# A change to a kernel

A Trainium2 kernel in Tile. Each change is traced through the code before it is run; then its result is given, and at the end why.

## The inputs

From the reference program:

~~~python
D_MODEL = 1024
BATCH = 1
SEQ = 4096
DEPTH = 1
DEC_BATCH = 1
DEC_SEQ = 2048
PAST_LEN = 128
HEAD_DIM = 64
ATTN_HEADS = 8
ATTN_KV_HEADS = 2
ATTN_GROUP = ATTN_HEADS // ATTN_KV_HEADS
ATTN_WIDTH = ATTN_HEADS * HEAD_DIM
ATTN_KV_WIDTH = ATTN_KV_HEADS * HEAD_DIM
WINDOW = 128
BLOCK = 128
REL_BUCKETS = 32
REL_MAX_DIST = 128
DN_HEADS = 4
DN_KEY_DIM = 64
DN_VAL_DIM = 64
DN_QK_WIDTH = DN_HEADS * DN_KEY_DIM
DN_WIDTH = DN_HEADS * DN_VAL_DIM
DN_CONV = 5
DN_CONV_DIM = 2 * DN_QK_WIDTH + DN_WIDTH
DN_CHUNK = 64
MEM_TOKENS = 256
MEM_HEADS = 4
MEM_WIDTH = MEM_HEADS * HEAD_DIM
MIX_WIDTH = ATTN_WIDTH + DN_WIDTH + MEM_WIDTH
IN_SPLITS = (ATTN_WIDTH, ATTN_KV_WIDTH, ATTN_KV_WIDTH, ATTN_WIDTH,
             DN_QK_WIDTH, DN_QK_WIDTH, DN_WIDTH, DN_WIDTH, 2 * DN_HEADS, 2 * DN_HEADS,
             MEM_WIDTH, MEM_WIDTH)
IN_WIDTH = 2 * ATTN_WIDTH + 2 * ATTN_KV_WIDTH + 2 * DN_QK_WIDTH + 2 * DN_WIDTH + 4 * DN_HEADS + 2 * MEM_WIDTH
LN_EPS = 1e-5
~~~

The reference program's inputs, by name, type and shape:

~~~text
x_prompt: float32 [1, 4096, 1024]
x_sample: float32 [1, 2048, 1024]
mem_prompt: float32 [1, 256, 1024]
mem_sample: float32 [1, 256, 1024]
ln_in_g: float32 [1024]
ln_in_b: float32 [1024]
rel_bias: float32 [32, 8]
w_in: float32 [1, 1024, 2832]
attn_sink: float32 [1, 8]
dn_conv: float32 [1, 5, 768]
dn_A_log: float32 [1, 2, 4]
dn_dt_bias: float32 [1, 2, 4]
dn_norm_g: float32 [1, 64]
w_mem_kv: float32 [1, 1024, 512]
w_out: float32 [1, 1024, 1024]
ln_g: float32 [1, 1024]
ln_b: float32 [1, 1024]
~~~

## The kernel

This version passes the check below. Parts that the changes do not touch are left out, as marked.

~~~python
import heapq
import math
from contextlib import ExitStack
import concourse.bass as bass
import concourse.tile as tile
from concourse import mybir
from concourse._compat import with_exitstack
F32 = mybir.dt.float32
F16 = mybir.dt.float16
BF16 = mybir.dt.bfloat16
I32 = mybir.dt.int32
AF = mybir.ActivationFunctionType
ALU = mybir.AluOpType
AX = mybir.AxisListType
PSUM = bass.MemoryType.PSUM
DRAM = bass.MemoryType.DRAM
P = 128
D = 1024
KB = D // P
# ... lines 20 to 23 left out
MT = 256
# ... lines 25 to 27 left out
ALPHA = 2.0 ** 0.25
LN_EPS = 1e-5
# ... lines 30 to 48 left out
class Plan:
# ... lines 50 to 58 left out
        self.rank = 0
        self.kept = []
        self.clear()
    def clear(self):
        self.ops = []
        self.acc = {}
        self.tile_seq = {}
        self.tile_key = {}
        self.held = self.kept
        self.kept = []
        for nm in self.held:
            self.claim(nm)
# ... lines 71 to 74 left out
    def keep(self, tiles):
        self.kept += [t.tensor.name for t in tiles]
    def engines(self):
        return [Queue(self, e) for e in ("DVE", "ACT", "POOL", "PE", "SP")]
    def pool(self, **kw):
        return Pool(self, self.tc.tile_pool(**kw), kw)
    @staticmethod
    def box(ap):
# ... lines 83 to 89 left out
        ps, pn = pat[0]
# ... lines 91 to 96 left out
        for _, k in list(ap.ap)[1:]:
            n *= k
        return n
    def cost(self, e, name, args, kw, outs, ins):
# ... lines 101 to 128 left out
        if e == "ACT":
            c = (52.0 if any(i.space == PSUM for i in ins) else 94.0) + 0.8333 * n
            c += 93.0 * sum(self.free(i) == 1 for i in ins)
            if "accum_out" in kw:
                c += 93.0
            return c
        if e == "POOL":
            if kw.get("op") == ALU.pow:
                return 298.0 + 165.0 * n
# ... lines 138 to 144 stand in the diff
        tot = es
        for _, k in o.ap:
            tot *= k
        if name == "dma_start_transpose":
            return 112.0 * tot / 32768.0
        run = []
        for a in (o, i):
            pat = [x for x in a.ap if x[1] > 1]
            w = es
            for st, k in reversed(pat):
                if st * es != w and (st != 1 or w != es):
                    break
                w *= k
            run.append(w)
        w = min(run)
        return tot / w / 16.0 * max(7.0, min(w, 512) / 22.5 * (2 if w < 512 else 1)) if w < 512 else tot / 360.0
    def add(self, e, name, args, kw):
        outs = [kw[k] for k in ("out", "accum_out") if isinstance(kw.get(k), bass.AP)]
# ... lines 163 to 166 left out
        ins = [a for a in pos if isinstance(a, bass.AP)]
# ... lines 168 to 213 left out
        tiles = sorted({a.tensor.name for a in outs + ins if a.tensor.name in self.tile_key})
        for nm in tiles:
            self.tile_key[nm][2] += 1
        self.ops.append(dict(e=e, name=name, args=args, kw=kw, deps=deps, tiles=tiles, rank=(self.rank + i, i),
                             cost=self.cost(e, name, args, kw, outs, ins),
                             dma=self.dma_hold(name, outs, ins) if e == "SP" else 0.0))
    def order(self):
# ... lines 221 to 228 left out
        live = {}
# ... lines 230 to 239 left out
        free_at = {e: 0.0 for e in self.eng}
# ... lines 241 to 249 left out
        def blocked(o):
            for nm in o["tiles"]:
                if nm not in allocated:
                    key, seq, _ = self.tile_key[nm]
                    if nxt.get(key, 0) != seq or live.get(key, 0) >= self.caps[key]:
                        return key
# ... lines 256 to 261 stand in the diff
        def why(i, e, now):
            c = []
            if e in last_on:
                c.append((free_at[e], "eng", last_on[e]))
            if i in dep_by:
                c.append((ready_at[i], "dep", dep_by[i]))
            if "park" in ops[i]:
                k = ops[i]["park"][1]
                if k in rel_by:
                    c.append((rel_by[k][0], "slot " + k[1], rel_by[k][1]))
# ... lines 272 to 282 left out
        now = 0.0
        while ev:
            now = ev[0][0]
            touched = set()
            while ev and ev[0][0] <= now:
                _, _, _, kind, x = heapq.heappop(ev)
# ... lines 289 to 300 left out
            while touched:
                e = touched.pop()
                h = heaps[e]
                while h and free_at[e] <= now:
                    _, i = heapq.heappop(h)
# ... lines 306 to 314 left out
                    o["why"] = why(i, e, now)
                    for nm in o["tiles"]:
                        if nm not in allocated:
# ... lines 318 to 321 left out
                            rel_by[key] = (now, i)
                            for y in parked.pop(key, []):
                                heapq.heappush(heaps[ops[y]["e"]], (ops[y]["rank"], y))
                                touched.add(ops[y]["e"])
                    out.append(i)
                    o["t"] = now
                    last_on[e] = i
                    c = o["cost"]
                    if e == "PE":
                        c *= ham(now, c)
# ... lines 332 to 339 stand in the diff
                    for k, lat in succ[i]:
                        t = now + 1.0 if lat < 0 else done + lat
                        if t >= ready_at[k]:
                            dep_by[k] = i
                        ready_at[k] = max(ready_at[k], t)
# ... lines 345 to 348 left out
                    for nm in o["tiles"]:
# ... lines 350 to 354 left out
        self.span = now
        return out
    def flush(self):
        if self.ops:
            with self.tc.manual_schedule():
                for i in self.order():
                    o = self.ops[i]
                    getattr(self.eng[o["e"]], o["name"])(*o["args"], **o["kw"])
        self.clear()
class Queue:
    def __init__(self, plan, e):
        self.plan, self.e = plan, e
    def __getattr__(self, name):
        return lambda *a, **k: self.plan.add(self.e, name, a, k)
class Pool:
    def __init__(self, plan, cm, kw):
        self.plan, self.cm, self.kw = plan, cm, kw
# ... lines 372 to 374 left out
    def __exit__(self, *a):
        self.plan.flush()
        return self.cm.__exit__(*a)
    def tile(self, shape, dtype, **k):
        t = self.p.tile(shape, dtype, **k)
        key = (id(self), k.get("tag") or k.get("name"))
        bufs = k.get("bufs") or self.kw.get("bufs", 1)
        if self.kw.get("space") != DRAM:
            self.plan.slot_of[t.tensor.name] = key
            self.plan.caps[key] = bufs
        return t
@with_exitstack
def encoder(ctx: ExitStack, tc: tile.TileContext, A, outs):
    nc = tc.nc
    plan = Plan(tc)
    V, S, G, T, Q = plan.engines()
# ... lines 391 to 394 left out
    NT = sum(lens)
    NP = NT // 2
    seq_of = [0] * lens[0] + [1] * lens[1]
# ... lines 398 to 400 left out
    def ctile(shape, dt, name):
        return const.tile(shape, dt, name=name, tag=name)
# ... lines 403 to 406 left out
    def sc1(name):
        nscal[0] += 1
        return scal[:, nscal[0] - 1:nscal[0]]
    ident = ctile([P, P], F16, "ident")
# ... lines 411 to 433 left out
    rowA = sc1("rowA")
    rowB = sc1("rowB")
# ... lines 436 to 438 left out
    nhalf = sc1("nhalf")
    V.memset(nhalf, -0.5)
    phalf = sc1("phalf")
    V.memset(phalf, 0.5)
    sp = ctx.enter_context(plan.pool(name="sp", bufs=2))
    def pow2(dst, src, num):
        t = sp.tile([P, 1], F32, tag="pw", name="pw")
        V.tensor_scalar(t, src, 1e-30, None, op0=ALU.max)
        V.tensor_scalar(t.bitcast(I32), t.bitcast(I32), 0x7F800000, None, op0=ALU.bitwise_and)
        V.reciprocal(t, t)
        V.tensor_scalar(t, t, 1.25 * num, None, op0=ALU.mult)
# ... lines 450 to 459 stand in the diff
    s_x = sc1("s_x")
    t0 = sp.tile([P, 2], F32, tag="t0", name="t0")
    V.tensor_reduce(t0[:, 0:1], grow, axis=AX.X, op=ALU.max, apply_absolute_value=True)
    V.tensor_reduce(t0[:, 1:2], brow, axis=AX.X, op=ALU.max, apply_absolute_value=True)
    V.tensor_tensor(nb_, t0[:, 0:1], t0[:, 1:2], op=ALU.add)
    V.tensor_scalar(nb_, nb_, 32.0, None, op0=ALU.mult)
    pow2(s_x, nb_, 2.0 ** 14)
    V.tensor_scalar(grow, grow, s_x, None, op0=ALU.mult)
    V.tensor_scalar(brow, brow, s_x, None, op0=ALU.mult)
    def stage_weights(pool, psp, c0, cols, o, dst, s_w, slots, extra=None):
        st = []
        for tag, size, bufs, parts in slots:
            x = pool.tile([P, size // 4], F32, tag=tag, name="stg", bufs=bufs)
            st += [x[:, i * cols:(i + 1) * cols] for i in range(parts)] if parts else [x[:, 0:min(cols, size // 4)]]
        views = []
        it = iter(st)
# ... lines 476 to 491 left out
        ps = [psp.tile([P, 512], F32, tag="pj", name="psn") for _ in range(2)]
        ne = 0 if extra is None else extra[2]
        for k in range(KB):
            sq = pool.tile([P, 1024], BF16, tag="acc", name="sq", bufs=3)
# ... lines 496 to 503 left out
        for k in range(KB):
            for v, f in views[k]:
                w = v.shape[1]
                S.activation(dst[:, 0, k, o + f:o + f + w], v, AF.Copy, scale=s_w)
                V.scalar_tensor_tensor(dst[:, 1, k, o + f:o + f + w], v, s_w, dst[:, 0, k, o + f:o + f + w],
                                       op0=ALU.mult, op1=ALU.subtract)
        yield
    def norm_to_scale(mx, s_w):
        n1 = sp.tile([P, 1], F32, tag="n1", name="n1")
        V.tensor_reduce(n1, mx, axis=AX.X, op=ALU.max)
        V.tensor_scalar(n1, n1, 1.05, 1e-30, op0=ALU.mult, op1=ALU.max)
        n2 = sp.tile([P, 1], F32, tag="n2", name="n2")
        G.tensor_tensor(n2, n1, phalf, op=ALU.pow)
        pow2(s_w, n2, 2.0 ** 13)
    C2 = 1280
    w2_d = dtile([P, 2, C2 // P, KB, P], F16, "w2_d")
    wo_d = dtile([P, 2, D // P, KB, P], F16, "wo_d")
    wm_d = dtile([P, 2, 4, KB, P], F16, "wm_d")
    s_w2, s_wo, s_wm = sc1("s_w2"), sc1("s_wo"), sc1("s_wm")
    def weight_units(pool, psp, wsrc, segs, dst, s_w, fac):
        chunks = [c0 + j for c0, w in segs for j in range(0, w, P)]
        mx = ctile([P, len(chunks)], F32, "wmx" + dst.tensor.name)
        sw = sc1("sw")
        units = []
        def load(c, q):
            x = pool.tile([P, 4, P], F32, tag="xw", name="xw", bufs=1)
            Q.dma_start(out=x, in_=wsrc[512 * q:512 * q + 512, c:c + P].rearrange("(k p) f -> p k f", p=P))
            return x
        def bound(i, c):
            sq = pool.tile([P, KB, P], BF16, tag="wst", name="sqw", bufs=1)
            for q in range(2):
                S.activation(sq[:, 4 * q:4 * q + 4], load(c, q), AF.Square)
            ps = psp.tile([P, 512], F32, tag="pw", name="psw", bufs=1)
            for k in range(KB):
                T.matmul(ps[:, 0:P], lhsT=onesb, rhs=sq[:, k], start=(k == 0), stop=(k == KB - 1))
            V.tensor_reduce(mx[:, i:i + 1], ps[:, 0:P], axis=AX.X, op=ALU.max)
        def scale():
            norm_to_scale(mx, s_w)
            V.tensor_scalar(sw, s_w, fac, None, op0=ALU.mult)
        def convert(i, c, q):
            x = load(c, q)
            hl = pool.tile([P, 2, 4, P], F16, tag="wst", name="hlw", bufs=1)
            split(None, hl[:, 0], hl[:, 1], x, scale=sw)
            Q.dma_start(out=dst[:, :, i, 4 * q:4 * q + 4], in_=hl)
        for i, c in enumerate(chunks):
            units.append(lambda i=i, c=c: bound(i, c))
        units.append(scale)
        for i, c in enumerate(chunks):
            for q in range(2):
                units.append(lambda i=i, c=c, q=q: convert(i, c, q))
        return units
    kmf_d = [dtile([P, 4, 2, MT], F16, f"kmf_d{s}") for s in range(2)]
    vmt_d = [dtile([P, 2, 2, 256], F16, f"vmt_d{s}") for s in range(2)]
    def memory_unit(pool, psp, m):
        s, tb = m // 2, m % 2
        kt = pool.tile([P, 4, 2, 2, 64], F16, tag="wst", name="kt", bufs=1)
        vt_ = pool.tile([P, 4, 256], F16, tag="xw", name="vtw", bufs=1)
        ps = psp.tile([P, 512], F32, tag="pw", name="psm", bufs=1)
        for a in range(2):
            xm = pool.tile([P, KB, P], F16, tag="wst", name="xm", bufs=1)
            Q.dma_start_transpose(out=xm, in_=xm_d[m][:, D * a:D * a + D])
            for c in range(4):
                for b in range(2 - a):
                    wm = pool.tile([P, KB, P], F16, tag="xw", name="wm", bufs=1)
# ... lines 568 to 575 left out
        kf_ = pool.tile([P, 8, P], F16, tag="xw", name="kfw", bufs=1)
        Q.dma_start_transpose(out=kf_, in_=kt.rearrange("p h a s d -> p (h a s d)"))
        Q.dma_start(out=kmf_d[s].rearrange("p h a m -> p (h a) m")[:, :, tb * P:(tb + 1) * P], in_=kf_)
        Q.dma_start(out=vmt_d[s][:, :, tb], in_=vt_[:, 0:2])
    xm_d = [dtile([P, 2 * D], F16, f"xm{t}") for t in range(4)]
    xhl_d = [dtile([P, 2 * D], F16, f"xhl{t}") for t in range(NT)]
# ... lines 582 to 590 left out
    def layer_norm_stats(pool, x, eps, tag):
        st = pool.tile([P, 2, 6], F32, tag=tag + "st", name="bst")
        for i in range(2):
            V.bn_stats(st[:, i, :], x[:, i * 512:(i + 1) * 512])
        return norm_scale(pool, st, eps, tag)
    def norm_scale(pool, st, eps, tag):
        mv = pool.tile([P, 2], F32, tag=tag + "mv", name="bmv")
        V.bn_aggr(mv, st.rearrange("p a b -> p (a b)"))
        rs = pool.tile([P, 2], F32, tag=tag + "rs", name="brs")
        V.tensor_scalar(mv[:, 1:2], mv[:, 1:2], eps, None, op0=ALU.add)
        G.tensor_tensor(rs[:, 0:1], mv[:, 1:2], nhalf, op=ALU.pow)
        V.scalar_tensor_tensor(rs[:, 1:2], mv[:, 0:1], -1.0, rs[:, 0:1], op0=ALU.mult, op1=ALU.mult)
        return rs
    def split(eng_hi, dst_h, dst_l, src, scale=None):
        if scale is None:
            S.activation(dst_h, src, AF.Copy)
            V.tensor_tensor(dst_l, src, dst_h, op=ALU.subtract)
        else:
            S.activation(dst_h, src, AF.Copy, scale=scale)
# ... lines 610 to 616 stand in the diff
        G.tensor_tensor(x, x, grow_in, op=ALU.mult)
        G.tensor_tensor(x, x, brow_in, op=ALU.add)
        hl = pool.tile([P, 2, D], F16, tag="xhl", name="xhl", bufs=1)
        split(None, hl[:, 0, :], hl[:, 1, :], x)
        flat = hl.rearrange("p a b -> p (a b)")
# ... lines 622 to 625 left out
    def mm3(out, stat, mov, start=True, stop=True):
        T.matmul(out, lhsT=stat[0], rhs=mov[0], start=start, stop=False)
        T.matmul(out, lhsT=stat[0], rhs=mov[1], start=False, stop=False)
        T.matmul(out, lhsT=stat[1], rhs=mov[0], start=False, stop=stop)
    NPAR = 2
    FR, NFR = "fr", 1
# ... lines 632 to 636 left out
    def dn_alloc(pool):
        for (nm, pr), shp in list(dstat.items()):
            dstat[nm, pr] = pool.tile(shp, F16, name=f"{nm}{pr}", tag=f"{nm}{pr}", bufs=1)
    def dn_static(dr):
        first = slice(0, 64) if dr == 0 else slice(64, 128)
        second = slice(64, 128) if dr == 0 else slice(0, 64)
        for s_ in dstat.values():
            V.memset(s_, 0.0)
        for pr in range(NPAR):
            for h in range(4):
                V.tensor_copy(dstat["b1", pr][second, h, :], ident[second, second])
        return first, second
    def dn_prep(pool, psp, dr, t):
        fm = pool.tile([P, 12, P], F16, tag="fm", name="fm", bufs=2)
        Q.dma_start_transpose(out=fm, in_=dst_d[t].rearrange("p h t s d -> p (h t s d)"))
# ... lines 652 to 662 left out
        T.matmul(psd3, lhsT=L, rhs=gu[:, 0], start=True, stop=False)
        T.matmul(psd3, lhsT=L, rhs=gu[:, 1], start=False, stop=False)
        T.matmul(psd3, lhsT=ident, rhs=M.unsqueeze(1).to_broadcast([P, 4, P]), start=False, stop=True)
# ... lines 666 to 669 left out
        for i, st in enumerate((U, L, ones16)):
# ... lines 671 to 699 left out
        Q.dma_start(out=vhl, in_=dv_d[d["t"]])
        d["v"] = vhl
        n32 = pool.tile([P, 2, 4, 64], F32, tag="n32", name="n32", bufs=2)
        Q.dma_start(out=n32, in_=dn_d[d["t"]])
# ... lines 704 to 709 left out
        Q.dma_start_transpose(out=kgfm, in_=kgtm.rearrange("p q h s d -> p (q h s d)"))
# ... lines 711 to 726 left out
        Q.dma_start(out=x, in_=nd.rearrange("b r p m -> p b r m"))
        Q.dma_start(out=a, in_=nd.unsqueeze(0).to_broadcast([4, nbk, 32, 4, 8]))
# ... lines 729 to 747 left out
        Q.dma_start(out=ud.rearrange("b r p m -> p b r m"), in_=x)
# ... lines 749 to 774 left out
        py = psy[:, 0:128].rearrange("p (h c) -> p h c", h=4)
# ... lines 776 to 797 left out
    scr_cur = [None]
# ... lines 799 to 804 left out
    def dn_chain(pool, psp, dr, d):
# ... lines 806 to 826 left out
        pb = psb[:, 0:256].rearrange("p (h d) -> p h d", h=4)
# ... lines 828 to 840 left out
        st = pool.tile([P, 4, 64], F32, tag="st_", name="st_", bufs=1)
        G.tensor_tensor(st, sf, eg[:, 2].unsqueeze(2).to_broadcast([P, 4, 64]), op=ALU.mult)
        sf2 = pool.tile([P, 4, 64], F32, tag="sf", name="sf", bufs=2)
        V.scalar_tensor_tensor(sf2, ps_, -(2.0 ** -10), st, op0=ALU.mult, op1=ALU.add)
        shl2 = pool.tile([P, 2, 4, 64], F16, tag="shl", name="shl", bufs=2)
        split(None, shl2[:, 0], shl2[:, 1], sf2)
        state["f"], state["hl"] = sf2, shl2
        pso = psp.tile([P, 512], F32, tag="dn", name="pso")
        po = pso[:, 0:256].rearrange("p (h d) -> p h d", h=4)
        for h in range(4):
            T.matmul(po[:, h], lhsT=kgfm[:, h], rhs=shl[:, 0, h], start=True, stop=False)
            T.matmul(po[:, h], lhsT=kgfm[:, h], rhs=shl[:, 1, h], start=False, stop=False)
            mm3(po[:, h], (phl[:, 0, h], phl[:, 1, h]), (rx[:, 0, h], rx[:, 1, h]), start=False)
        return psd_flat(po)
    def psd_flat(po):
# ... lines 856 to 865 stand in the diff
        src = seqs[seq_of[t]][0][pos_of[t] * P:(pos_of[t] + 1) * P, :]
        front(pa, src, xT_of[t // 2][:, :, t % 2, :], xhl_d[t])
    def front_pair(pp):
        xT_of[pp] = pa.tile([P, 16, 2, P], F16, tag="xT", name="xT", bufs=2)
        for tb in range(2):
            front_tile(2 * pp + tb)
    s_wf, s_wt = sc1("s_wf"), sc1("s_wt")
    stage_f = stage_weights(pa, pj, OFF_DQ, CF, CT, w1, s_wf,
                            [("apt", 3072, 3, 0)] * 3 + [("aphl", 3072, 2, 0)] * 2 + [("lg", 3088, 3, 0)] * 3)
    xT_of[0] = pa.tile([P, 16, 2, P], F16, tag="xT", name="xT", bufs=2)
# ... lines 876 to 878 left out
    wab = pa.tile([P, KB, 16], F32, tag="wab", name="wab", bufs=1)
    stage_t = stage_weights(pa, pj, OFF_AQ, 768, 0, w1, s_wt,
                            [("qktm", 3072, 2, 0)] * 2 + [("cb", 6240, 2, 2), ("xT", 8192, 2, 2)]
# ... lines 882 to 904 left out
        Q.dma_start(out=sink, in_=A["attn_sink"][0].partition_broadcast(P))
        V.tensor_scalar(sinks, sink, isc, None, op0=ALU.mult)
# ... lines 907 to 910 left out
        Q.dma_start(out=rt, in_=A["rel_bias"].rearrange("b h -> h b"))
        drw = pa.tile([P, RW], F32, tag="cth", name="drw", bufs=2)[0:8]
# ... lines 913 to 923 left out
        Q.dma_start(out=drow, in_=drw)
        Q.dma_start(out=skew.rearrange("h q r -> q h r"), in_=drow.partition_broadcast(P))
# ... lines 926 to 944 left out
        V.tensor_reduce(cs, cw, axis=AX.X, op=ALU.add, apply_absolute_value=True)
        V.tensor_reduce(cm, cs, axis=AX.X, op=ALU.max)
# ... lines 947 to 951 left out
        V.tensor_scalar(cw, cw, wsc, None, op0=ALU.mult)
        t3 = sc1("t3")
        pow2(t3, s_k, 1.0)
        V.tensor_scalar(hisk, t3, 0.5, None, op0=ALU.mult)
        prod(eps_k, s_k, s_k, 4.0e-6)
        Q.dma_start(out=dtb, in_=A["dn_dt_bias"][0].rearrange("a h -> (a h)").partition_broadcast(P))
        Q.dma_start(out=nea, in_=A["dn_A_log"][0].rearrange("a h -> (a h)").partition_broadcast(P))
        S.activation(nea, nea, AF.Exp)
        V.tensor_scalar(nea, nea, -1.0, None, op0=ALU.mult)
    NLG = 2
    NOV = 2
    lgp = [pl.tile([P, 512], F32, name=f"pslg{i}", tag=f"pslg{i}", bufs=1) for i in range(NLG)]
    nlg = [0]
    for ps in lgp:
# ... lines 966 to 971 left out
    def proj(pp):
        xT = xT_of.pop(pp)
        c = pa.tile([P, 6, 260], F32, tag="cb", name="cb", bufs=2)
        cb[pp] = c
        for f0 in (0, 2, 4):
            ps = pj.tile([P, 2, 256], F32, tag="pj", name="psf")
            for f in range(2):
                o = CT + (f0 + f) * P
                for k in range(KB):
                    for i, (a, b) in enumerate(((0, 0), (0, 1), (1, 0))):
                        T.matmul(ps[:, f], lhsT=w1[:, a, k, o:o + P],
                                 rhs=xT[:, 8 * b + k].rearrange("p t q -> p (t q)"),
                                 start=(k == 0 and i == 0), stop=(k == KB - 1 and i == 2))
            S.activation(c[:, f0:f0 + 2, 2:258], ps, AF.Copy, scale=2.0 ** -14)
# ... lines 986 to 994 left out
        if pos_of[t + 1] == lens[seq_of[t]] - 1:
            G.memset(c[:, :, 258:260], 0.0)
        abt = pa.tile([P, 2, 16], F32, tag="ab", name="ab", bufs=2)
        ab[pp] = abt
        for tb in range(2):
# ... lines 1000 to 1006 stand in the diff
            for dst, c0, w in ((ps, 0, 512), (ps2, 512, 272)):
                for k in range(KB):
                    for i, (a, b) in enumerate(((0, 0), (0, 1), (1, 0))):
                        T.matmul(dst[:, 0:w], lhsT=xT[:, 8 * a + k, tb, :], rhs=w1[:, b, k, c0:c0 + w],
                                 start=(k == 0 and i == 0), stop=(k == KB - 1 and i == 2))
            p3 = ps.rearrange("p (h d) -> p h d", h=8)
            split(None, qktm[:, 0:8, 0, :], qktm[:, 0:8, 1, :], p3, scale=2.0 ** -14)
            kk = qktm[:, 8:12].rearrange("p (g a) s d -> p g a s d", g=2)
# ... lines 1015 to 1019 left out
            flat = qktm.rearrange("p c s d -> p (c s d)")
            Q.dma_start_transpose(out=qfm, in_=flat[:, 0:1024])
            Q.dma_start_transpose(out=kfm, in_=flat[:, 1024:1536])
            qf[t], kf[t], vt[t] = qfm, kfm, vtm
    def attention(t):
# ... lines 1025 to 1028 left out
        c0 = 1 + kbs[0] * P
        c1 = c0 + nk * P
        lo, hi = (c0, c1 + 1) if kbs[-1] == 2 else (c0 - 1, c1)
        for g in range(KVH):
            oat = pa.tile([P, 4, 64], F32, tag="oat", name="oat", bufs=2)
            po = pl.tile([P, 4, 64], F32, tag="ov", name="psov", bufs=NOV)
            mx = pa.tile([P, 4, 4], F32, tag="mx", name="mx", bufs=2)
            lgs = []
            for h2 in range(2):
                lg = pa.tile([P, 2, 386], F32, tag="lg", name="lg", bufs=3)
                lgs.append(lg)
                for hh in range(2):
                    h = 4 * g + 2 * h2 + hh
                    ps = lgp[nlg[0] % NLG]
# ... lines 1043 to 1076 left out
        e = pa.tile([P, 2, 16], F32, tag="gx", name="gx", bufs=1)
# ... lines 1078 to 1091 left out
        V.tensor_scalar(z, z, 0.0, None, op0=ALU.max)
# ... lines 1093 to 1095 left out
        V.tensor_tensor(g, g, nea.unsqueeze(1).to_broadcast([P, 2, 8]), op=ALU.mult)
# ... lines 1097 to 1100 left out
    def conv(pp):
# ... lines 1102 to 1110 left out
            th = pa.tile([P, 2, 256], F32, tag="cth", name="cth", bufs=2)
# ... lines 1112 to 1119 left out
        for tb in range(2):
            t = 2 * pp + tb
            n32 = pa.tile([P, 2, 4, 64], F32, tag="n32", name="n32", bufs=2)
            sq = pa.tile([P, 2, 4, 64], F32, tag="nsq", name="nsq", bufs=1)
            ss = pa.tile([P, 2, 8], F32, tag="nss", name="nss", bufs=2)
# ... lines 1125 to 1143 left out
    def dn_front(pool, psp, dr, tiles):
        ds = [dn_prep(pool, psp, dr, t) for t in tiles]
        dn_invert(pool, dr, ds, scr_cur[0])
        return ds
    def dn_back(pool, psp, dr, tiles, ds, emit_out):
        for i, (t, d) in enumerate(zip(tiles, ds)):
            dn_level(pool, psp, dr, i % NPAR, d)
            first = pos_of[t] == 0 if dr == 0 else pos_of[t] == lens[seq_of[t]] - 1
            if first:
                dn_reset(pool)
            po = dn_chain(pool, psp, dr, d)
            emit_out(t, po)
    units = [lambda m=m: front(pa, seqs[m // 2][1][(m % 2) * P:(m % 2 + 1) * P, :], None, xm_d[m])
             for m in range(4)]
    units += weight_units(pa, pj, A["w_mem_kv"][0], [(0, 512)], wm_d, s_wm, 1.0)
    units += [lambda m=m: memory_unit(pa, pj, m) for m in range(4)]
    units += weight_units(pa, pj, A["w_in"][0], [(OFF_AZ, 512), (OFF_DZ, 256), (OFF_MZ, 256), (OFF_MQ, 256)],
                          w2_d, s_w2, 1.0)
    units += weight_units(pa, pj, A["w_out"][0], [(0, D)], wo_d, s_wo, 1.0 / ALPHA)
    for i in range(NP + 1):
        if i + 1 < NP:
            front_pair(i + 1)
        if i < NP:
            proj(i)
            gates(i)
        if i > 0:
            conv(i - 1)
            attention(2 * i - 1)
        if i < NP:
            attention(2 * i)
        for _ in range(min(len(units), -(-len(units) // (NP + 1 - i)))):
            units.pop(0)()
    uu2, u2, um = sc1("uu2"), sc1("u2"), sc1("um")
    t4 = sc1("t4")
    prod(t4, s_x, s_w2)
    pow2(uu2, t4, 1.0)
    V.tensor_scalar(u2, uu2, 2.0 ** 14, None, op0=ALU.mult)
    t5 = sc1("t5")
# ... lines 1182 to 1184 left out
    V.tensor_scalar(huu2, uu2, 0.5, None, op0=ALU.mult)
    scm, nscm = sc1("scm"), sc1("nscm")
    prod(scm, u2, um, 0.125)
    V.tensor_scalar(nscm, scm, -1.0, None, op0=ALU.mult)
    ngrow = ctile([P, 64], F32, "ngrow")
    Q.dma_start(out=ngrow, in_=A["dn_norm_g"][0].partition_broadcast(P))
    by = sp.tile([P, 4], F32, tag="by", name="by")
# ... lines 1192 to 1196 left out
    byx = sc1("byx")
    prod(byx, by[:, 3:4], u2, 2.0 ** 15 * 1.01)
    s_y = sc1("s_y")
    pow2(s_y, byx, 2.0 ** 14)
    c_d, c_a, c_m = sc1("c_d"), sc1("c_a"), sc1("c_m")
    prod(c_d, huu2, s_y)
    prod(c_a, c_d, u1)
    prod(c_m, c_d, um)
    V.tensor_scalar(ngrow, ngrow, c_d, None, op0=ALU.mult)
    ys = sc1("ys")
    prod(ys, s_y, s_wo)
    kap = sc1("kap")
    isx = sc1("isx")
    pow2(isx, s_x, 1.0)
    prod(kap, ys, isx)
    idk = ctile([P, P], BF16, "idk")
    V.tensor_scalar(idk, ident, kap, None, op0=ALU.mult)
    eps2 = sc1("eps2")
# ... lines 1215 to 1269 stand in the diff
                h = 2 * hp + h2
                for i in range(2):
                    T.matmul(ps[:, h2], lhsT=qfm[:, h], rhs=kmf[:, h, i], start=(i == 0), stop=(i == 1))
            V.tensor_reduce(mx[:, 0, hs], ps, axis=AX.X, op=ALU.max)
            V.tensor_scalar(mx[:, 1, hs], mx[:, 0, hs], nscm, PSC, op0=ALU.mult, op1=ALU.add)
            for h2 in range(2):
                h = 2 * hp + h2
                S.activation(p32[:, h2], ps[:, h2], AF.Exp, scale=scm, bias=mx[:, 1, h:h + 1],
                             accum_out=mx[:, 2, h:h + 1])
            phl = pb.tile([P, 2, 2, MT], F16, tag="mphl", name="mphl", bufs=2)
            split(None, phl[:, 0], phl[:, 1], p32)
            pt = pb.tile([P, 2, 2, 2, P], F16, tag="mpt", name="mpt", bufs=2)
            Q.dma_start_transpose(out=pt.rearrange("p a h k q -> p (a h k) q"),
                                  in_=phl.rearrange("p a h s -> p (a h s)"))
            for h2 in range(2):
                h = 2 * hp + h2
                for tb in range(2):
                    mm3(po[:, h], (pt[:, 0, h2, tb], pt[:, 1, h2, tb]),
                        (vmt[:, 0, tb, 64 * h:64 * h + 64], vmt[:, 1, tb, 64 * h:64 * h + 64]),
# ... lines 1289 to 1291 left out
        om = pb.tile([P, 4, 64], F32, tag="om", name="om", bufs=1)
        V.tensor_tensor(om, po, mx[:, 3].unsqueeze(2).to_broadcast([P, 4, 64]), op=ALU.mult)
        gm = gt_[:, 768:1024]
        G.tensor_tensor(gm, om.rearrange("p h d -> p (h d)"), gm, op=ALU.mult)
        oa = pb.tile([P, 512], F32, tag="oa", name="oa", bufs=2)
        Q.dma_start(out=oa, in_=oat_d[t])
        V.scalar_tensor_tensor(gt_[:, 0:512], oa, c_a, gt_[:, 0:512], op0=ALU.mult, op1=ALU.mult)
        Q.dma_start(out=gdn_d[t], in_=gt_[:, 512:768])
        yhl = pb.tile([P, 2, 768], F16, tag="yhl", name="yhl", bufs=2)
        for c0, c1, w in ((0, 0, 512), (768, 512, 256)):
# ... lines 1302 to 1308 stand in the diff
            memory(t)
    def out_f(t, po):
        o = pb.tile([P, 4, 64], F32, tag="ofs", name="ofs", bufs=1)
        S.activation(o, po, AF.Copy)
        Q.dma_start(out=of_d[t], in_=o.rearrange("p h d -> p (h d)"))
    todo = [(0, (2 * p, 2 * p + 1)) for p in range(NP)] + [(1, (2 * p + 1, 2 * p)) for p in reversed(range(NP))]
    fr = []
    nprep = [0]
    def ahead(i):
        while len(fr) < min(i + 1, len(todo)):
            dr, p = todo[len(fr)]
            fr.append(dn_front(pn, pd2, dr, p))
    def prep2(i):
        while nprep[0] < min(i + 1, len(todo)):
            for d in fr[nprep[0]]:
                dn_prep2(pn, d)
            nprep[0] += 1
    def pipe(i0, emit_out, rest):
        for i in range(i0, i0 + NP):
# ... lines 1328 to 1330 left out
            dn_back(pn, pd2, dr, p, fr[i], emit_out)
            ahead(i + 2)
            plan.rank = LAG
            for t in p:
                rest(t)
            plan.rank = 0
# ... lines 1337 to 1371 stand in the diff
        G.tensor_tensor(ss[:, 1], ss[:, 0], nhalf.to_broadcast([P, 4]), op=ALU.pow)
# ... lines 1373 to 1398 stand in the diff
        V.tensor_tensor(r, r, brow, op=ALU.add)
# ... lines 1400 to 1406 stand in the diff
_OUT_OF = ['x_prompt', 'x_sample']
def kernel(**inputs):
    import numpy as _np
    import concourse.bacc as _bacc
# ... lines 1411 to 1414 left out
    arrays, args, outs = {}, {}, []
    for name in _INS:
        a = _np.ascontiguousarray(inputs[name])
        arrays[f"in_{name}_dram"] = a
        args[name] = nc.dram_tensor(f"in_{name}_dram", a.shape, _mybir.dt.from_np(a.dtype), kind="ExternalInput").ap()
    for i, name in enumerate(_OUT_OF):
        outs.append(nc.dram_tensor(f"out_{i}_dram", inputs[name].shape, F32, kind="ExternalOutput").ap())
# ... lines 1422 to 1425 left out
~~~

## The check

Each version is built for the chip and then run in the instruction-level simulator with its race detector on. The run must end, and the outputs must be finite and agree with the reference within bounds. A version can fail by a data race, a semaphore race, a deadlock, NaN or inf, wrong values, a read of memory that it has not written, or a refusal by the build. The simulator fills memory that was never written with NaN and refuses most reads of bytes that still belong to an earlier tile. Tile gives a tile its slot at its first write; tiles of one tag take their slots in the order in which the code first writes them, while other ready work may be reordered; a deadlock over slots is found when the kernel is built. The race detector takes semaphore waits and drains, with what follows from them, as order. Queue order serves between TensorE's matmuls and transposes, except in the row-tile case below; on another engine it does not order a compute instruction's write after an earlier compute instruction's read, whatever the distance. It also counts as data races, when nothing orders them, two engines on one PSUM bank and 32-partition quadrant, reads included; two matmuls from different row tiles of one tiling mode into one bank and quadrant; and two Pool instructions in which different Q7 cores both read or both write the same 16 partitions, the cores being counted from each operand's start partition. A wait on an engine's compute instruction covers its earlier compute instructions. Most reads of SBUF or PSUM bytes last written under another tensor's name are refused, padding included.

## Change 1, to the kernel above

~~~diff
--- before.py
+++ after.py
@@ -138,7 +138,7 @@
             if name == "memset":
                 return 35.0 + 0.84 * n
             return 150.0 + (1.66 if wide else 2.1) * n
-        return max(1200.0, 370.0 + self.dma_hold(name, outs, ins)) if name == "dma_start_transpose" else 500.0
+        return 1200.0 if name == "dma_start_transpose" else 500.0
     def dma_hold(self, name, outs, ins):
         o, i = outs[0], ins[0]
         es = mybir.dt.size(o.dtype)
@@ -256,6 +256,8 @@
             return None
         win = {}
         W = 3413.0
+        RING = 915.0
+        ring = []
         last_on = {}
         dep_by = {}
         rel_by = {}
@@ -332,8 +334,18 @@
                     free_at[e] = now + c
                     done = free_at[e]
                     if e == "SP":
-                        s = max(now + (1275.0 if o["name"] == "dma_start_transpose" else 1125.0), dma_free)
+                        tr = o["name"] == "dma_start_transpose"
+                        s = max(now + (1275.0 if tr else 1125.0), dma_free)
                         dma_free = s + o["dma"]
+                        if tr:
+                            ring.append((dma_free, o["dma"]))
+                            room = RING
+                            for end, w in reversed(ring):
+                                if w > room:
+                                    free_at[e] = max(free_at[e], end - room)
+                                    break
+                                room -= w
+                            del ring[:-4]
                         done = dma_free + 950.0
                     heapq.heappush(ev, (free_at[e], 1, cnt, "f", e))
                     cnt += 1
@@ -450,10 +462,13 @@
         V.tensor_scalar(dst.bitcast(I32), t.bitcast(I32), 0x7F800000, None, op0=ALU.bitwise_and)
     def prod(dst, a, b, c=1.0):
         V.scalar_tensor_tensor(dst, a, c, b, op0=ALU.mult, op1=ALU.mult)
+    wq = ctx.enter_context(plan.pool(name="wq", bufs=1))
+    gx = ctx.enter_context(plan.pool(name="gx", bufs=1))
+    pj = ctx.enter_context(plan.pool(name="pj", bufs=3, space=PSUM))
     p1 = ExitStack()
-    wq1 = p1.enter_context(plan.pool(name="wq1", bufs=1))
-    grow = wq1.tile([P, D], F32, name="grow", tag="grow")
-    brow = wq1.tile([P, D], F32, name="brow", tag="brow")
+    biasp = p1.enter_context(plan.pool(name="biasp", bufs=1))
+    grow = biasp.tile([P, D], F32, name="grow", tag="grow")
+    brow = biasp.tile([P, D], F32, name="brow", tag="brow")
     Q.dma_start(out=grow, in_=A["ln_in_g"].partition_broadcast(P))
     Q.dma_start(out=brow, in_=A["ln_in_b"].partition_broadcast(P))
     nb_ = sc1("nb_")
@@ -610,7 +625,7 @@
             V.scalar_tensor_tensor(dst_l, src, scale, dst_h, op0=ALU.mult, op1=ALU.subtract)
     grow_in, brow_in = grow, brow
     def front(pool, src_rows, xT_out, hl_dram=None):
-        x = pool.tile([P, D], F32, tag="x", name="x", bufs=3)
+        x = gx.tile([P, D], F32, tag="x", name="x", bufs=3)
         Q.dma_start(out=x, in_=src_rows)
         rs = layer_norm_stats(pool, x, LN_EPS, "f")
         S.activation(x, x, AF.Identity, scale=rs[:, 0:1], bias=rs[:, 1:2])
@@ -856,10 +871,9 @@
         return po
     CT = 784
     CF = 768
-    w1 = wq1.tile([P, 2, KB, CT + CF], F16, name="w1", tag="w1")
-    biasp = p1.enter_context(plan.pool(name="biasp", bufs=1))
+    WS = 2 * KB * (CT + CF)
+    w1 = wq.tile([P, 2, KB, CT + CF], F16, name="w1", tag="w")
     pa = p1.enter_context(plan.pool(name="pa", bufs=1))
-    pj = p1.enter_context(plan.pool(name="pj", bufs=3, space=PSUM))
     pl = p1.enter_context(plan.pool(name="pl", bufs=2, space=PSUM))
     xT_of = {}
     def front_tile(t):
@@ -1000,7 +1014,7 @@
             t = 2 * pp + tb
             qktm = pa.tile([P, 12, 2, 64], F16, tag="qktm", name="qktm", bufs=2)
             qfm = pa.tile([P, 8, P], F16, tag="qfm", name="qfm", bufs=3)
-            kfm = pa.tile([P, 4, P], F16, tag="kfm", name="kfm", bufs=5)
+            kfm = gx.tile([P, 4, P], F16, tag="kfm", name="kfm", bufs=5)
             vtm = pa.tile([P, 2, P], F16, tag="vtm", name="vtm", bufs=5)
             ps = pj.tile([P, 512], F32, tag="pj", name="psq")
             ps2 = pj.tile([P, 512], F32, tag="pj", name="psk2")
@@ -1215,55 +1229,62 @@
     prod(eps2, ys, ys, LN_EPS / ALPHA ** 2)
     epso = sc1("epso")
     prod(epso, s_k, s_k, RMS_EPS * 128.0 * 128.0)
-    p1.close()
-    p23 = ExitStack()
-    p2 = ExitStack()
-    pn = p23.enter_context(plan.pool(name="pn", bufs=1))
-    pd2 = p23.enter_context(plan.pool(name="pd2", bufs=2, space=PSUM))
-    scr_cur[0] = p23.enter_context(plan.pool(name="scr", bufs=2, space=DRAM))
-    pj2 = p2.enter_context(plan.pool(name="pj2", bufs=3, space=PSUM))
-    wq2 = p2.enter_context(plan.pool(name="wq2", bufs=1, side="right"))
-    w2 = wq2.tile([P, 2, C2 // P, KB, P], F16, name="w2", tag="w2")
-    pb = p2.enter_context(plan.pool(name="pb", bufs=1, side="right"))
-    dn_alloc(pn)
-    dn_static(0)
-    kmfs = [wq2.tile([P, 4, 2, MT], F16, name=f"kmf{s}", tag=f"kmf{s}") for s in range(2)]
-    vmts = [wq2.tile([P, 2, 2, 256], F16, name=f"vmt{s}", tag=f"vmt{s}") for s in range(2)]
+    wk2 = wq.tile([P, WS], F16, name="w2", tag="w")
+    nw2 = 2 * C2 * KB
+    w2 = wk2[:, 0:nw2].rearrange("p (a c k f) -> p a c k f", a=2, c=C2 // P, k=KB)
+    kmfs = [wk2[:, nw2 + 2048 * i:nw2 + 2048 * (i + 1)].rearrange("p (h a m) -> p h a m", h=4, a=2) for i in range(2)]
     for c in range(0, C2 // P, 2):
         for a in range(2):
             Q.dma_start(out=w2[:, a, c:c + 2], in_=w2_d[:, a, c:c + 2])
-    for s in range(2):
-        Q.dma_start(out=kmfs[s], in_=kmf_d[s])
-        Q.dma_start(out=vmts[s], in_=vmt_d[s])
+    for i in range(2):
+        Q.dma_start(out=kmfs[i], in_=kmf_d[i])
     gated = {}
-    def gate_proj(t):
-        xT = pb.tile([P, 16, P], F16, tag="xT2", name="xT2", bufs=2)
+    def gate_proj(t, xT, pool, tags):
         Q.dma_start_transpose(out=xT, in_=xhl_d[t])
-        gt_ = pb.tile([P, D], F32, tag="gate", name="gate", bufs=3)
-        qtm = pb.tile([P, 4, 2, 64], F16, tag="qtm", name="qtm", bufs=2)
+        gt_ = gx.tile([P, D], F32, tag="x", name="gate", bufs=3)
+        qtm = pool.tile([P, 4, 2, 64], F16, tag=tags[0], name="qtm", bufs=2)
         for c0, w in ((0, 512), (512, 512), (1024, 256)):
-            ps = pj2.tile([P, 512], F32, tag="pj", name="psg2")
+            ps = pj.tile([P, 512], F32, tag="pj", name="psg2")
             for k in range(KB):
                 for i, (a, b) in enumerate(((0, 0), (0, 1), (1, 0))):
                     T.matmul(ps[:, 0:w], lhsT=xT[:, 8 * a + k, :], rhs=w2[:, b, c0 // P:(c0 + w) // P, k, :],
                              start=(k == 0 and i == 0), stop=(k == KB - 1 and i == 2))
             if w == 512:
-                tnh = pb.tile([P, 512], F32, tag="tnh", name="tnh", bufs=2)
+                tnh = pool.tile([P, 512], F32, tag=tags[1], name="tnh", bufs=2)
                 S.activation(tnh, ps, AF.Tanh, scale=huu2)
                 V.scalar_tensor_tensor(gt_[:, c0:c0 + w], tnh, 1.0, ps, op0=ALU.add, op1=ALU.mult)
             else:
                 p3 = ps[:, 0:256].rearrange("p (h d) -> p h d", h=4)
                 split(None, qtm[:, :, 0, :], qtm[:, :, 1, :], p3, scale=2.0 ** -14)
-        qfm = pb.tile([P, 4, P], F16, tag="qfm", name="qfm", bufs=2)
+        qfm = gx.tile([P, 4, P], F16, tag="kfm", name="qfm", bufs=5)
         Q.dma_start_transpose(out=qfm, in_=qtm.rearrange("p h s d -> p (h s d)"))
         gated[t] = gt_, qfm
+    EARLY = 3
+    for t in range(EARLY):
+        if t % 2 == 0:
+            xTe = pa.tile([P, 16, 2, P], F16, tag="xT", name="xT", bufs=2)
+        gate_proj(t, xTe[:, :, t % 2, :], pa, ("qktm", "cth"))
+    plan.keep([wk2] + [x for g in gated.values() for x in g])
+    p1.close()
+    p23 = ExitStack()
+    pn = p23.enter_context(plan.pool(name="pn", bufs=1))
+    pd2 = p23.enter_context(plan.pool(name="pd2", bufs=2, space=PSUM))
+    scr_cur[0] = p23.enter_context(plan.pool(name="scr", bufs=2, space=DRAM))
+    pb = p23.enter_context(plan.pool(name="pb", bufs=1, side="right"))
+    dn_alloc(pn)
+    dn_static(0)
+    vmts = {}
     def memory(t):
-        kmf, vmt = kmfs[seq_of[t]], vmts[seq_of[t]]
+        sq_ = seq_of[t]
+        if sq_ not in vmts:
+            vmts[sq_] = pb.tile([P, 2, 2, 256], F16, name="vmt", tag="vmt", bufs=1)
+            Q.dma_start(out=vmts[sq_], in_=vmt_d[sq_])
+        kmf, vmt = kmfs[sq_], vmts[sq_]
         gt_, qfm = gated.pop(t)
         mx = pb.tile([P, 4, 4], F32, tag="mmx", name="mmx", bufs=2)
-        po = pj2.tile([P, 4, 64], F32, tag="po", name="psmo", bufs=1)
+        po = pj.tile([P, 4, 64], F32, tag="pw", name="psmo", bufs=1)
         for hp in range(2):
-            ps = pj2.tile([P, 2, MT], F32, tag="pj", name="psml")
+            ps = pj.tile([P, 2, MT], F32, tag="pj", name="psml")
             p32 = pb.tile([P, 2, MT], F32, tag="p32", name="p32", bufs=2)
             hs = slice(2 * hp, 2 * hp + 2)
             for h2 in range(2):
@@ -1302,7 +1323,9 @@
             split(None, yhl[:, 0, c1:c1 + w], yhl[:, 1, c1:c1 + w], gt_[:, c0:c0 + w])
         Q.dma_start(out=yhl_d[t], in_=yhl)
     def gate_mem(t):
-        gate_proj(t)
+        if t >= EARLY:
+            xT = pb.tile([P, 16, P], F16, tag="xT2", name="xT2", bufs=2)
+            gate_proj(t, xT, pb, ("qtm", "tnh"))
         if t > 0:
             memory(t - 1)
         if t == NT - 1:
@@ -1337,35 +1360,32 @@
     PRE = 0
     LAG = 500
     pipe(0, out_f, gate_mem)
-    plan.keep([v for f in fr[NP:] for d in f for v in d.values() if isinstance(v, bass.AP)])
-    p2.close()
-    p3 = ExitStack()
-    pj3 = p3.enter_context(plan.pool(name="pj3", bufs=4, space=PSUM))
-    pc = p3.enter_context(plan.pool(name="pc", bufs=1, side="right"))
-    wo = pc.tile([P, 2, D // P, KB, P], F16, name="wo", tag="wo")
+    wk3 = wq.tile([P, WS], F16, name="wo", tag="w")
+    nwo = 2 * D * KB
+    wo = wk3[:, 0:nwo].rearrange("p (a c k f) -> p a c k f", a=2, c=D // P, k=KB)
+    grow = wk3[:, nwo:nwo + 2 * D].bitcast(F32)
+    brow = wk3[:, nwo + 2 * D:nwo + 4 * D].bitcast(F32)
     for c in range(0, D // P, 2):
         for a in range(2):
             Q.dma_start(out=wo[:, a, c:c + 2], in_=wo_d[:, a, c:c + 2])
-    grow = pc.tile([P, D], F32, name="grow", tag="grow")
-    brow = pc.tile([P, D], F32, name="brow", tag="brow")
     Q.dma_start(out=grow, in_=A["ln_g"][0].partition_broadcast(P))
     Q.dma_start(out=brow, in_=A["ln_b"][0].partition_broadcast(P))
     dn_static(1)
     osum = {}
     def out_b(t, po):
-        of_ = pc.tile([P, 4, 64], F32, tag="of", name="of", bufs=3)
+        of_ = pb.tile([P, 4, 64], F32, tag=("tnh", "p32")[t % 2], name="of", bufs=2)
         Q.dma_start(out=of_.rearrange("p h d -> p (h d)"), in_=of_d[t])
         V.tensor_tensor(of_, of_, po, op=ALU.add)
         osum[t] = of_
     def finish(t):
         of_ = osum.pop(t)
-        yd = pc.tile([P, 4, 64], F32, tag="yd", name="yd", bufs=2)
+        yd = pb.tile([P, 4, 64], F32, tag="oa", name="yd", bufs=2)
         Q.dma_start(out=yd.rearrange("p h d -> p (h d)"), in_=gdn_d[t])
-        yT = pc.tile([P, 2, 8, P], F16, tag="yT", name="yT", bufs=2)
+        yT = pb.tile([P, 2, 8, P], F16, tag="xT2", name="yT", bufs=2)
         for a in range(2):
             Q.dma_start_transpose(out=yT[:, a, 0:6], in_=yhl_d[t][:, a])
-        sq = pc.tile([P, 4, 64], F32, tag="osq", name="osq", bufs=1)
-        ss = pc.tile([P, 2, 4], F32, tag="oss", name="oss", bufs=2)
+        sq = pb.tile([P, 4, 64], F32, tag="om", name="osq", bufs=1)
+        ss = pb.tile([P, 2, 4], F32, tag="mmx", name="oss", bufs=2)
         S.activation(sq, of_, AF.Square)
         V.tensor_reduce(ss[:, 0], sq, axis=AX.X, op=ALU.add)
         V.tensor_scalar(ss[:, 0], ss[:, 0], 1.0 / 64.0, epso, op0=ALU.mult, op1=ALU.add)
@@ -1373,26 +1393,28 @@
         G.tensor_tensor(yd, yd, ngrow.unsqueeze(1).to_broadcast([P, 4, 64]), op=ALU.mult)
         G.tensor_tensor(yd, of_, yd, op=ALU.mult)
         V.tensor_tensor(yd, yd, ss[:, 1].unsqueeze(2).to_broadcast([P, 4, 64]), op=ALU.mult)
-        yhl = pc.tile([P, 2, 256], F16, tag="ydh", name="ydh", bufs=2)
+        yhl = gx.tile([P, 2, 256], F16, tag="kfm", name="ydh", bufs=5)
         split(None, yhl[:, 0], yhl[:, 1], yd.rearrange("p h d -> p (h d)"))
         for a in range(2):
             Q.dma_start_transpose(out=yT[:, a, 6:8], in_=yhl[:, a])
-        xh = pc.tile([P, 2, D], F16, tag="xh", name="xh", bufs=2)
-        Q.dma_start(out=xh.rearrange("p a b -> p (a b)"), in_=xhl_d[t])
-        r = pc.tile([P, D], F32, tag="r", name="r", bufs=2)
-        st = pc.tile([P, 2, 6], F32, tag="ost", name="ost", bufs=2)
+        xh = [pb.tile([P, D], F16, tag=g, name="xh", bufs=2) for g in ("mphl", "mpt")]
+        for a in range(2):
+            Q.dma_start(out=xh[a], in_=xhl_d[t][:, D * a:D * a + D])
+        r = gx.tile([P, D], F32, tag="x", name="r", bufs=3)
+        st = pb.tile([P, 2, 6], F32, tag="ost", name="ost", bufs=2)
         pss = []
         for i, c0 in enumerate((0, 512)):
-            ps = pj3.tile([P, 512], F32, tag="pj", name="pso2")
+            last = i == 1 and t % 2 == 0
+            ps = pj.tile([P, 512], F32, tag="pw" if last else "pj", name="pso2", bufs=1 if last else 3)
             pss.append(ps)
             for a in range(2):
-                T.matmul(ps, lhsT=idk, rhs=xh[:, a, c0:c0 + 512], start=(a == 0), stop=False)
+                T.matmul(ps, lhsT=idk, rhs=xh[a][:, c0:c0 + 512], start=(a == 0), stop=False)
             for j, k in enumerate((0, 1, 2, 3, 6, 7, 4, 5)):
                 for a, b in ((0, 0), (0, 1), (1, 0)):
                     T.matmul(ps, lhsT=yT[:, a, j, :], rhs=wo[:, b, c0 // P:c0 // P + 4, k, :],
                              start=False, stop=(j == 7 and a == 1))
             V.bn_stats(st[:, i, :], ps)
-        rs = norm_scale(pc, st, eps2, "o")
+        rs = norm_scale(pb, st, eps2, "o")
         for i, c0 in enumerate((0, 512)):
             S.activation(r[:, c0:c0 + 512], pss[i], AF.Identity, scale=rs[:, 0:1], bias=rs[:, 1:2])
         G.tensor_tensor(r, r, grow, op=ALU.mult)
@@ -1400,7 +1422,6 @@
         dst = seqs[seq_of[t]][2][pos_of[t] * P:(pos_of[t] + 1) * P, :]
         Q.dma_start(out=dst, in_=r)
     pipe(NP, out_b, finish)
-    p3.close()
     p23.close()
 _INS = ['x_prompt', 'x_sample', 'mem_prompt', 'mem_sample', 'ln_in_g', 'ln_in_b', 'rel_bias', 'w_in', 'attn_sink',
         'dn_conv', 'dn_A_log', 'dn_dt_bias', 'dn_norm_g', 'w_mem_kv', 'w_out', 'ln_g', 'ln_b']
~~~

### Trace

1. The diff, hunk by hunk.
- Line 138: a transpose costs a flat 1200 in the `Plan` cost model.
- Lines 256 and 332: `RING` and `ring` delay `free_at["SP"]` after transposes.
- Line 450: pools `wq`, `gx` (new) and `pj` (PSUM) are opened in `ctx`; `grow` and `brow` move to `biasp`.
- Line 610: `front`'s `x` moves to `gx`, tag "x", 3 slots.
- Line 856: `w1` moves to `wq`, tag "w", 1 slot; `WS` is new.
- Line 1000: `kfm` moves to `gx`, tag "kfm", 5 slots.
- Line 1215: `wk2` (tag "w") holds `w2` and `kmfs`; `gate_proj` takes `xT`, `pool`, `tags`; three early calls run in `pa` before `p1.close()`; `vmt` becomes lazy with 1 slot; `po` takes `pj` tag "pw".
- Line 1302: `gate_mem` calls `gate_proj` only for `t >= EARLY`.
- Line 1337: `p2.close()` and its `keep` go; `wk3` (tag "w") holds `wo`, `grow`, `brow`; `of_`, `yd`, `yT`, `sq`, `ss` reuse `pb` tags.
- Line 1373: `yhl` takes "kfm", `xh` takes "mphl" and "mpt", `r` takes "x", `ps` takes "pj" or "pw".
- Line 1400: `p3.close()` goes.

2. Cost hunks. They alter only times inside `order()`. The event for `free_at[e]` is pushed after the new block, so the queue is still woken. `dma_hold` is still called in `add`.

3. Sizes in tag "w". `WS` = 2·8·1552 = 24832 F16, 49664 B, equal to `w1`. `nw2` = 2·1280·8 = 20480; `kmfs` end at 20480 + 4096 = 24576 ≤ 24832. Each 2048 splits as 4·2·256, matching `kmf_d`. `nwo` = 16384; `brow` ends at 16384 + 4096 = 20480. `grow` starts at byte 32768, a multiple of 4, and 2048 F16 become 1024 F32. The loop `range(0, 10, 2)` with both `a` writes all of `w2`, and `range(0, 8, 2)` all of `wo`. The tail of each tile is never read.

4. PSUM banks. `pj` has "pj" ×3 and "pw" ×1: 4 banks, the same as in phase 1 before. Later phases: before, `pj2` held 3 + 1 and `pj3` held 4, each beside `pd2`; now `pj` holds 4 beside `pd2`. The count stays the same in every phase.

5. Early gates, first write order. Tag "x": NT = 32 + 16 = 48, NP = 24. All `front` calls are written before `gate_proj(0)`, so gates 0, 1, 2 come last and fill 3 of 3 slots. Tag "kfm": five slots, three `qfm` kept; the attention `kfm` tiles are freed by attention, which needs nothing from the gates. `wk2` waits for the last reader of `w1`; the printed readers are in `proj(23)`. `xTe` for t = 2 writes only `[:, :, 0, :]`, and `lhsT=xT[:, 8 * a + k, :]` reads only that half. `qtm` (1024 B) fits "qktm" (3072 B); `tnh` (2048 B) equals "cth".

6. Is the strided transpose destination `xTe[:, :, t % 2, :]` legal? It steps 512 B between blocks and starts at byte 0 or 256 of the tile, which keeps the 32-byte alignment that the Trainium skill ("DMA: Bandwidth & Descriptors") requires for a 2-byte transpose into SBUF. All transposes are issued on `Q`, one stream.

7. Across `p1.close()`. `keep` lists `wk2`, three `gt_`, three `qfm`; `clear()` claims them after the first flush. Do later `clear()` calls drop the claims? `p1.close()` exits `pl`, `pa`, `biasp`, and each `__exit__` calls `flush()`, which calls `clear()`; the second one sets `held` to an empty list. The bodies of `claim` and of the start of `order` are left out, so the planner's view is not decidable. If the claims are lost, the planner sees `wk2` first touched in phase 2 by the `kmf` read in `memory(0)` and by `gate_proj(3)`, and numbers it ahead of `wk3`; that matches code order. For "x", code order is memory(0) before gate 3, likewise consistent.

8. Slot cycle on "x" in phase 2. Order of code: `gate_mem(0)` nothing; (1) `memory(0)`; (2) `memory(1)`; (3) `gate_proj(3)`, `memory(2)`. Gate 3 needs a slot: gate 0 is freed by `memory(0)`, which needs `vmt`, "pj", "pw" and slots of further `pb` tags. Middle, t = 20: live gates 19 and 20 in code order, 2 ≤ 3. End: `gate_proj(47)`, `memory(46)`, `memory(47)`; then `r` tiles follow, each freed by its output DMA. Could the planner, blind to a held slot, issue gate 3's VectorE write ahead of `memory(0)`'s VectorE reads? With caps of 3 and lost claims, gate 3 needs gate 0 counted live and two uncounted slots look free. Ranks favour `memory(0)` by code index, but gate 3 depends on little. This is possible only if `claim` is lost, which the omitted lines decide; it stays open.

9. `vmt` with one slot. `vmts[1]` is written in `memory(32)`, after the last reader of `vmts[0]`, `memory(31)`, in code. `vmt_d` is written by `memory_unit` in phase 1.

10. Phases 2 and 3 now share one flush. `fr` tiles stay within it, so the removed `keep` is not needed. The removed close carried a plan flush and released the pools of `p2`; `yhl_d`, `gdn_d`, `of_d` stay ordinary tile dependencies. `wk3` waits for `memory(47)`'s last read of `kmfs`; `memory(47)` depends on nothing from phase 3. `front` uses `grow_in`, and its last call is in phase 1.

11. `of_` slots. `dn_back` calls `out_b` for both tiles of a pair, (47, 46), before `finish`. 47 takes "p32", 46 takes "tnh"; the next pair (45, 44) takes the second slot of each. In code order one tile per tag is live. Sizes: 1024 B in 2048 B. `yd` 1024 B in "oa" 2048 B; `yT` 4096 B equals "xT2"; `sq` 1024 B equals "om"; `ss` 32 B in 64 B; `yhl` 1024 B equals "kfm"; each `xh[a]` 2048 B equals "mphl" and "mpt" (2·2·256·2, 2·2·2·128·2). `xh[a]` is columns `D·a`, as `xh[:, a]` was.

12. `finish` PSUM. t = 47 takes two "pj"; t = 46 takes one "pj" and "pw". Both banks of a tile are held until the activations after `norm_scale`. Two odd-even tiles need 3 + 1 = 4, which exists; a further tile waits on activations that depend only on their own tile. Each `ps` is a full bank opened by `start=(a == 0)`. `memory`'s `po` is 1024 B in "pw", freed by `om`, before any `finish` in code.

13. SBUF. Phase 1 is unchanged: tiles only moved. Phase 2 before: `wq2` 40960 + 8192 + 4096 = 53248, plus gate 12288 and qfm 2048 = 67584. Now: 49664 + 12288 + 5120 + vmt 2048 + ost and norm tags, about 69500. Growth is about 2 KiB; `pn` is left out, so the total cannot be formed.

14. Weighing. No certain fault is found. Possible ones, in order: a slot deadlock from the planner's claims (steps 7, 8), then lack of space (step 13). The riskiest new access is `wk3` overwriting `w2`, closed by the shared `tag="w"` with one slot. A pass is the forecast.

Verdict before the run: it passes the check (chance of passing: 62 in 100).

### Result

The version deadlocked.

~~~text
DeadlockException: Deadlock detected!
Tile gate_21897 (needed by I-27192, InstTensorScalarPtr from kernel.py::374) is waiting for a slot of tag 'x' of pool 'gx' (bufs=3); all of that tag's slots are held by gate_2914, gate_2922, gate_2931.
Tile psk_21697 (needed by I-27208, InstMatmult from kernel.py::374) is waiting for a slot of tag 'fr' of pool 'pd2' (bufs=1); all of that tag's slots are held by psk_21696.
Tile fm_21765 (needed by I-27219, InstDmaTransposeAnt from kernel.py::374) is waiting for a slot of tag 'fm' (without tag= or offset=, a tile's tag is its name) of pool 'pn' (bufs=2); all of that tag's slots are held by fm_21688, fm_21699.
If the tiles on a line above must be live at the same time, raise bufs= for their tag or give some of them another tag.
  line 1443, in kernel: with _tile.TileContext(nc) as tc:
~~~

## Trying a fix

Steps 7 and 8 found this hazard. `gate_21897`, likely `gate_proj(3)`'s, is written by I-27192 while `gate_2914`, `gate_2922`, `gate_2931` fill all three slots; empty flushes in `p1.close()` erased their claims. `psk_21697` and `fm_21765` likely wait behind it. The claims must survive.

~~~diff
--- before.py
+++ after.py
@@ -373,5 +373,5 @@
                     o = self.ops[i]
                     getattr(self.eng[o["e"]], o["name"])(*o["args"], **o["kw"])
-        self.clear()
+            self.clear()
 class Queue:
     def __init__(self, plan, e):
~~~

The first flush of `p1.close()` has operations and still claims the kept tiles; the empty flushes after it now leave those claims alone. The planner then counts three live tiles of tag "x" and holds `gate_proj(3)` until `memory(0)` frees one. The risks are the left-out handling of `held`, which the earlier kernel also cleared before any planning, and a later slot fault that this deadlock hid. Chance of passing: 72 in 100.

The patched version passed the check.

The run bears out the cause: with the `self.clear()` indented under `if self.ops:`, the deadlock is gone and the version passes the check; it was not run on a chip. The patch cures the fault for the check and keeps the three early gates. It gives up only the reset after an empty flush, and makes the planner's later writes heed kept slots. The body of `claim`, how `order()` uses `held`, and that the "fr" and "fm" waits stem from this stall, were guesses at left-out lines.

## Why change 1 failed

The deciding rule is in the code: `clear()` carries over only what `kept` holds at that moment, so a second `clear()` without a new `keep` forgets the first one's claims. Before the change nothing was kept across `p1.close()`, and the gates' tag lived in `pb`, opened afterwards. `p2.close()` lost its claims too; the printed lines do not show why its order survived. `flush` issues the planner's order under `tc.manual_schedule()`, which fixes each engine's order, so a blocked write holds back what stands behind it on its engine.

On a chip. The build stops while the instructions are being ordered, so no program exists and nothing reaches a chip.

The trace in hindsight. Step 7 found the mechanism: "the second one sets `held` to an empty list". Step 8 then backed away: "This is possible only if `claim` is lost, which the omitted lines decide; it stays open." The printed `clear()` points to the loss by itself: it resets `tile_key` and `tile_seq` and then loops over an empty `held`. The patched version changes only when `clear()` runs, and passes.

Step 7's "For "x", code order is memory(0) before gate 3, likewise consistent" checked one gate only. `gate_mem(3)` calls `gate_proj(3)` before `memory(2)`, so gate 3 is touched before gate 2. If tiles are numbered at first touch, which likely happens in left-out lines, the planner counts at most two live tiles ahead of gate 3 under a cap of 3, while all three slots are held. Step 8's "two uncounted slots look free" miscounts: gates 0 and 1 both come ahead of gate 3, so only gate 2's slot wrongly looks free.

Step 14 ranked this deadlock first and still forecast a pass. Its second fault, lack of space, did not appear in the patched version either.

To carry over. When tiles are kept alive across the closing of a pool stack in a kernel with its own scheduler, count how many times the flush and reset run during the close and check that the record of held slots survives every one. If kept tiles hold slots of a tag and the record of them is lost, the scheduler may take those slots for free and queue a later write of that tag ahead of the instructions that free one.
